# A change to a kernel

A Trainium2 kernel in Tile. Each change is traced through the code before it is run; then its result is given, and at the end why.

## The inputs

From the reference program:

~~~python
D_MODEL = 1024
BATCH = 1
SEQ = 512
DEPTH = 2
HG_HEADS = 4
HG_DK = 128
HG_DV = 128
HG_WIDTH = HG_HEADS * HG_DK
HG_CHUNK = 64
AT_HEADS = 8
AT_KV_HEADS = 2
AT_HEAD_DIM = 64
AT_WIDTH = AT_HEADS * AT_HEAD_DIM
AT_KV_WIDTH = AT_KV_HEADS * AT_HEAD_DIM
WINDOW = 128
ATT_BLOCK = 128
N_BRANCH = 2
D_FF = 2816
N_NORMS = 6
EPS = 1e-6
IN_SIZES = (HG_WIDTH, HG_WIDTH, HG_WIDTH, HG_WIDTH,
            AT_WIDTH, AT_KV_WIDTH, AT_KV_WIDTH, D_MODEL, D_MODEL)
D_IN = sum(IN_SIZES)
IN_SPLITS = tuple(int(v) for v in np.cumsum(IN_SIZES)[:-1])
D_BRANCH = 512
D_MIX = 3 * D_BRANCH
A_HEADS = 4
A_QK_DIM = 64
A_V_DIM = 2 * A_QK_DIM
A_QK_COLS = A_HEADS * 2 * A_QK_DIM
A_V_COLS = A_HEADS * A_V_DIM
B_HEADS = 4
B_QK_DIM = 64
B_V_DIM = 128
B_QK_COLS = B_HEADS * B_QK_DIM
B_V_COLS = B_HEADS * B_V_DIM
RET_CHUNK = 128
ROPE_BASE = 10000.0
C_GROUPS = 4
C_GROUP_DIM = D_BRANCH // C_GROUPS
POOL_WINDOWS = (2, 4, 8, 16)
NUM_BUCKETS = 32
MAX_DISTANCE = 128
Q_BLOCK = 128
def setup_inputs(seed=0):
    out = dict(first_inputs(seed))
    for name, value in second_inputs(seed + 1).items():
        if name != "x":
            out[name + "_2"] = value
    return out
def setup_inputs(seed=0):
    import zlib
    import numpy as np
    out = dict(_drawn_inputs(seed))
    spreads = {}
    factors = {'attn_sinks': 2.673, 'diff_subln_w_2': 5.914, 'pool_scale_2': 2.741, 'rel_bias_2': 5.241}
    for name, (base, spread) in spreads.items():
        noise = np.random.default_rng([zlib.crc32(name.encode()), seed]).standard_normal(out[name].shape)
        drawn = base * np.exp(spread * noise) if base else spread * noise
        out[name] = __import__('jax').numpy.asarray(drawn.astype(out[name].dtype))
    for name, factor in factors.items():
        out[name] = (out[name] * factor).astype(out[name].dtype)
    return out
~~~

## The kernel

This version passes the check below. Parts that the changes do not touch are left out, as marked.

~~~python
import math
from contextlib import ExitStack
import numpy as np
import concourse.bass as bass
import concourse.bacc as bacc
import concourse.tile as tile
from concourse import mybir
from concourse.bass_utils import run_bass_kernel_spmd
from concourse.masks import make_identity
F32 = mybir.dt.float32
F32R = mybir.dt.float32r
AF = mybir.ActivationFunctionType
ALU = mybir.AluOpType
AX = mybir.AxisListType
PSUM = bass.MemoryType.PSUM
DRAM = bass.MemoryType.DRAM
P = 128
T = 512
NT = T // P
KT = 8
EPS = 1e-6
NEG = 1e30
class K:
    pass
def setup(tc, ctx, a):
# ... lines 26 to 28 left out
    k.cp = ctx.enter_context(tc.tile_pool(name="cp", bufs=1))
    k.xp = ctx.enter_context(tc.tile_pool(name="xp", bufs=8))
    k.wp = ctx.enter_context(tc.tile_pool(name="wp", bufs=3))
    k.rp = ctx.enter_context(tc.tile_pool(name="rp", bufs=2))
    k.psA = ctx.enter_context(tc.tile_pool(name="psA", bufs=4, space=PSUM))
    k.psB = ctx.enter_context(tc.tile_pool(name="psB", bufs=4, space=PSUM))
    k.ident = k.cp.tile([P, P], F32, name="ident")
    make_identity(nc, k.ident)
    k.ones = k.cp.tile([P, P], F32, name="ones")
    nc.gpsimd.memset(k.ones, 1.0)
    k.onesr = k.cp.tile([P, P], F32R, name="onesr")
    nc.scalar.copy(k.onesr, k.ones)
    k.eps = k.cp.tile([P, 1], F32, name="eps")
    nc.gpsimd.memset(k.eps, EPS)
    return k
def load_gains(k):
    nc, a = k.nc, k.a
    rows = k.cp.tile([P, P], F32, name="grows")
# ... lines 47 to 60 left out
    pt = psm(k)
    nc.tensor.transpose(pt[:, :n], rows[:n], k.ident[:n, :n])
    k.gT = k.cp.tile([P, P], F32, name="gT")
    nc.vector.tensor_copy(k.gT[:, :n], pt[:, :n])
    k.gTh = k.cp.tile([P, P], F32, name="gTh")
    nc.vector.tensor_scalar(k.gTh[:, :n], k.gT[:, :n], 0.5, None, op0=ALU.mult)
def gains(k, name, idx, n, half=False):
    c = k.gcol[name] + idx * n
    return (k.gTh if half else k.gT)[:, c : c + n]
def psa(k):
    return k.psA.tile([P, T], F32, name="mm", tag="mm")
def psm(k):
    return k.psB.tile([P, T], F32, name="sm", tag="sm")
def mm3(nc, ps, lh, ll, rh, rl, start, stop):
    nc.tensor.matmul(ps, lh, rh, start=start, stop=False)
    nc.tensor.matmul(ps, lh, rl, start=False, stop=False)
    nc.tensor.matmul(ps, ll, rh, start=False, stop=stop)
def load(k, src, n, w=256):
    raw = k.wp.tile([P, 2048], F32, name="raw", tag="raw")
    v = raw[:, : n * w].rearrange("p (k c) -> p k c", k=n)
    k.nc.sync.dma_start(v, src.rearrange("(k p) c -> p k c", p=P))
    return v
def split(k, s):
    n, w = s.shape[1], s.shape[2]
    wh = k.wp.tile([P, 1024], F32R, name="wh", tag="wh")
    wl = k.wp.tile([P, 1024], F32R, name="wl", tag="wl")
    wh = wh[:, : n * w].rearrange("p (k c) -> p k c", k=n)
    wl = wl[:, : n * w].rearrange("p (k c) -> p k c", k=n)
    k.nc.scalar.copy(wh, s)
    k.nc.vector.tensor_tensor(wl, s, wh.bitcast(F32), op=ALU.subtract)
    return wh, wl
def proj(k, ps, w, x):
    wh, wl = w
    xh, xl = x
    n = len(xh)
    for i in range(n):
        mm3(k.nc, ps, wh[:, i], wl[:, i], xh[i], xl[i], i == 0, i == n - 1)
def tiles_of(k, wsrc, x):
    n = len(x[0])
    cols = wsrc.shape[1]
    w = 2048 // n
    for c0 in range(0, cols, w):
        cw = min(w, cols - c0)
        raw = load(k, wsrc[:, c0 : c0 + cw], n, cw)
        for m in range(cw // P):
            ws = split(k, raw[:, :, m * P : (m + 1) * P])
            ps = psa(k)
            proj(k, ps, ws, x)
            yield ps
def token_tiles(k, wsrc, x):
# ... lines 111 to 114 left out
    ps = [psa(k) for _ in range(NT)]
# ... lines 116 to 127 left out
def newacc(k):
    return k.rp.tile([P, T], F32, name="acc", tag="acc")
def accum(k, acc, src, first):
    nc = k.nc
    if first:
        nc.scalar.activation(acc, src, AF.Square)
        return
    sq = k.rp.tile([P, T], F32, name="sq", tag="sq")
    nc.scalar.activation(sq, src, AF.Square)
    nc.gpsimd.tensor_tensor(acc, acc, sq, op=ALU.add)
def stats(k, acc):
    nc = k.nc
    ps = psm(k)
    for j in range(NT):
        nc.tensor.matmul(ps[:, j : j + 1], acc[:, j * P : (j + 1) * P], k.ones[:, 0:1], start=True, stop=True)
    st = k.rp.tile([P, 2, NT], F32, name="st", tag="st")
    rs = k.rp.tile([P, NT], F32, name="rs", tag="rs")
    nc.scalar.activation(rs, ps[:, :NT], AF.Sqrt, scale=1.0 / (KT * P), bias=k.eps[:, 0:1])
    nc.vector.tensor_scalar(st[:, 0], ps[:, :NT], 1.0 / (KT * P), EPS, op0=ALU.mult, op1=ALU.add)
    nc.vector.reciprocal(rs, rs)
    nc.vector.tensor_tensor(st[:, 1], rs, rs, op=ALU.mult)
    nc.vector.scalar_tensor_tensor(st[:, 1], st[:, 1], -0.5, st[:, 0], op0=ALU.mult, op1=ALU.mult)
    nc.vector.scalar_tensor_tensor(rs, st[:, 1], 1.5, rs, op0=ALU.add, op1=ALU.mult)
    dg = k.rp.tile([P, NT, P], F32, name="dg", tag="dg", bufs=1)
    nc.vector.tensor_tensor(dg, k.ident.unsqueeze(1).to_broadcast([P, NT, P]),
                            rs.unsqueeze(2).to_broadcast([P, NT, P]), op=ALU.mult)
    pb = psm(k)
    nc.tensor.matmul(pb, k.ones, dg.rearrange("p a b -> p (a b)"), start=True, stop=True)
    r = k.rp.tile([P, T], F32, name="r", tag="r")
    nc.scalar.copy(r, pb)
    return rs, r
def xhl(k):
    return (k.xp.tile([P, T], F32R, name="xh", tag="xh"), k.xp.tile([P, T], F32R, name="xl", tag="xl"))
def hilo(k, h, l, src, scale=None):
    nc = k.nc
    if scale is None:
        nc.scalar.copy(h, src)
        nc.vector.tensor_tensor(l, src, h.bitcast(F32), op=ALU.subtract)
    else:
        nc.scalar.activation(h, src, AF.Copy, scale=scale)
        nc.vector.scalar_tensor_tensor(l, src, scale, h.bitcast(F32), op0=ALU.mult, op1=ALU.subtract)
def xupdate(k, x32, y, gc, r, gn):
    nc = k.nc
    hs, ls, acc = [], [], newacc(k)
# ... lines 172 to 182 left out
def load_x(k, x):
    nc = k.nc
    x32 = [k.xp.tile([P, T], F32, name="x32", tag="x32") for _ in range(KT)]
    with k.tc.tile_pool(name="xin", bufs=4) as xi:
        xs = []
        for j in range(NT):
            t = xi.tile([P, KT * P], F32, name="xin")
            nc.sync.dma_start(t, x[j * P : (j + 1) * P])
            xs.append(t)
        for i in range(KT):
            pt = psm(k)
# ... lines 194 to 197 left out
def ffn(k, ap, wg, wu, wd, x, r):
# ... lines 199 to 201 left out
    for ti, (m0, n) in enumerate([(0, 8), (8, 8), (16, 6)]):
        ah, al = [], []
        for mp in range(m0, m0 + n, 2):
            rg = load(k, wg[:, mp * P : mp * P + 256], KT)
            ru = load(k, wu[:, mp * P : mp * P + 256], KT)
            for m in range(2):
# ... lines 208 to 212 left out
                g1 = ap.tile([P, T], F32, name="g1", tag="g1", bufs=2)
                nc.vector.tensor_tensor(g1, psg, r, op=ALU.mult)
                nc.scalar.activation(g1, g1, AF.Silu)
                u1 = ap.tile([P, T], F32, name="u1", tag="u1", bufs=2)
                nc.vector.tensor_tensor(u1, psu, r, op=ALU.mult)
                nc.gpsimd.tensor_tensor(u1, u1, g1, op=ALU.mult)
                h = ap.tile([P, T], F32R, name="ah", tag="ah", bufs=8)
                l = ap.tile([P, T], F32R, name="al", tag="al", bufs=8)
# ... lines 221 to 223 left out
        for mp in range(0, KT, 2):
            rd = load(k, wd[m0 * P : (m0 + n) * P, mp * P : mp * P + 256], n)
            for m in range(2):
# ... lines 227 to 229 left out
                if ti == 0:
                    y[i] = ap.tile([P, T], F32, name="y", tag="y", bufs=KT)
# ... lines 232 to 237 left out
def ffn_block(k, x32, x, acc, l, wg, wu, wd, post, gn):
    with k.tc.tile_pool(name="ap", bufs=2) as ap:
        rs, r = stats(k, acc)
        y, yacc = ffn(k, ap, k.a[wg][l], k.a[wu][l], k.a[wd][l], x, r)
        _, r = stats(k, yacc)
        return xupdate(k, x32, y, gains(k, "norm_gains", l * 6 + post, KT, half=True), r, gn)
def gate2(k, tmp, ps, r):
    nc = k.nc
    t = tmp("gt")
    nc.vector.scalar_tensor_tensor(t, ps, 0.5, r, op0=ALU.mult, op1=ALU.mult)
    th = tmp("gth")
    nc.scalar.activation(th, t, AF.Tanh)
    return t, th
def head_norm(k, tmp, o):
    nc = k.nc
    sq = k.rp.tile([P, T], F32, name="sq", tag="sq")
    nc.scalar.activation(sq, o, AF.Square)
    h, l = tmp("hnh", F32R), tmp("hnl", F32R)
    hilo(k, h, l, sq)
    ps = psm(k)
    nc.tensor.matmul(ps, k.onesr, h, start=True, stop=False)
    nc.tensor.matmul(ps, k.onesr, l, start=False, stop=True)
    nc.scalar.activation(sq, ps, AF.Ln, scale=1.0 / P, bias=k.eps[:, 0:1])
    nc.scalar.activation(sq, sq, AF.Exp, scale=-0.5)
    return sq
def silu_gate(k, tmp, ps, r):
    t, th = gate2(k, tmp, ps, r)
    k.nc.vector.scalar_tensor_tensor(t, th, 1.0, t, op0=ALU.add, op1=ALU.mult)
    return t
def gated_norm(k, tmp, po, gcol, ps, r, oh, ol):
    nc = k.nc
    t = silu_gate(k, tmp, ps, r)
    n = head_norm(k, tmp, po)
    nc.gpsimd.tensor_tensor(po, po, n, op=ALU.mult)
    if gcol is None:
        nc.gpsimd.tensor_tensor(po, po, t, op=ALU.mult)
    else:
        nc.vector.scalar_tensor_tensor(po, po, gcol, t, op0=ALU.mult, op1=ALU.mult)
    hilo(k, oh, ol, po)
def maker(pool, bufs):
    return lambda name, dt=F32: pool.tile([P, T], dt, name=name, tag="tmp" + ("r" if dt is F32R else ""), bufs=bufs)
# ... lines 279 to 293 left out
def softplus_tail(k, t, src, bias=0.0):
    nc = k.nc
    if isinstance(bias, float):
        nc.scalar.activation(t, src, AF.Abs)
    else:
        nc.scalar.activation(t, src, AF.Identity, bias=bias)
        nc.scalar.activation(t, t, AF.Abs)
    nc.scalar.activation(t, t, AF.Exp, scale=-1.0)
    nc.scalar.activation(t, t, AF.Ln, bias=k.ones[:, 0:1])
    return t
def hgrn(k, x, rs, r, l, ox):
    nc, a, tc = k.nc, k.a, k.tc
    w = a["w_in"][l]
    with ExitStack() as st:
        p = st.enter_context(tc.tile_pool(name="hg", bufs=2))
        tmp = maker(p, 4)
        m = p.tile([P, 9 * P], F32R, name="cm", bufs=1)
        mk = p.tile([P, 8 * P], F32, name="cmk", bufs=1)
# ... lines 312 to 316 left out
        if l > 0:
            lb = p.tile([P, 6, 4], F32, name="lb", bufs=1)
            c1, L, n1, lnlb, lnoml = (lb[:, i] for i in (0, 1, 2, 3, 4))
            src = a["hgrn_lower_bounds"].rearrange("l (h p) -> (l h) p", p=P)
            hb = p.tile([8, P], F32, name="hb", bufs=1)
            nc.gpsimd.dma_start(hb, src)
            pt = psm(k)
            nc.tensor.transpose(pt[:, :8], hb, k.ident[:8, :8])
            nc.vector.tensor_copy(n1, pt[:, :4])
            nc.vector.tensor_tensor(c1, n1, pt[:, 4:8], op=ALU.subtract)
# ... lines 327 to 333 left out
        for j, ps in enumerate(token_tiles(k, w[:, 1024:1536], x)):
            t = p.tile([P, T], F32, name="v", bufs=NT)
# ... lines 336 to 339 left out
        for h in range(4):
            hs = slice(h * P, (h + 1) * P)
            z = tmp("z")
            nc.vector.tensor_tensor(z, next(fgen), r, op=ALU.mult)
            L = softplus_tail(k, tmp("L"), z)
            kT = p.tile([P, T], F32, name="kT")
# ... lines 346 to 351 left out
            if l > 0:
                L = softplus_tail(k, tmp("L"), z, c1[:, h : h + 1])
                nc.vector.tensor_scalar(z, z, c1[:, h : h + 1], 0.0, op0=ALU.add, op1=ALU.max)
                nc.vector.scalar_tensor_tensor(z, z, lnlb[:, h : h + 1], L, op0=ALU.add, op1=ALU.add)
            pt = psm(k)
            for c in range(NT):
                nc.tensor.transpose(pt[:, c * P : (c + 1) * P], z[:, c * P : (c + 1) * P], k.ident)
            gh = p.tile([P, T], F32R, name="gh")
            gl = p.tile([P, T], F32R, name="gl")
            hilo(k, gh, gl, pt)
            pt = psm(k)
            for c in range(NT - 1):
# ... lines 364 to 367 left out
            nc.scalar.activation(kdT[:, : 3 * P], pt[:, : 3 * P], AF.Exp)
            nc.vector.tensor_tensor(kdT[:, : 3 * P], kdT[:, : 3 * P], kT[:, : 3 * P], op=ALU.mult)
            pt = psm(k)
            for c in range(NT - 1):
                nc.tensor.transpose(pt[:, c * P : (c + 1) * P], kdT[:, c * P : (c + 1) * P], k.ident)
            kd = p.tile([P, 3 * P], F32, name="kd")
            nc.scalar.copy(kd, pt[:, : 3 * P])
            t, th = gate2(k, tmp, next(qgen), r)
            q = p.tile([P, T], F32, name="q")
            nc.vector.scalar_tensor_tensor(q, th, 1.0, t, op0=ALU.add, op1=ALU.mult)
            o = ox[h]
            state = None
            for c in range(NT):
                cs = slice(c * P, (c + 1) * P)
                e = p.tile([P, 8, P], F32, name="e", bufs=2)
                for b in range(2):
                    ps = psm(k)
                    nc.tensor.matmul(ps, gh[:, cs], m[:, b * T : (b + 1) * T], start=True, stop=False)
                    nc.tensor.matmul(ps, gl[:, cs], m[:, b * T : (b + 1) * T], start=False, stop=True)
                    nc.scalar.activation(e[:, b * 4 : b * 4 + 4].rearrange("p a b -> p (a b)"), ps, AF.Exp)
                kc, qc = kT[:, cs], q[:, cs]
                xl_ = p.tile([P, 7, P], F32, name="xl_")
                nc.vector.tensor_tensor(xl_, e[:, 0:7], kc.unsqueeze(1).to_broadcast([P, 7, P]), op=ALU.mult)
                if 0 < c < NT - 1:
                    gend = p.tile([P, 1], F32, name="gend")
                    nc.gpsimd.tensor_copy(gend, e[:, 7, P - 1 : P])
                nc.vector.tensor_tensor(e, e, qc.unsqueeze(1).to_broadcast([P, 8, P]), op=ALU.mult)
                sm = p.tile([P, 8, P], F32, name="sm_")
                for b in range(2):
                    ps = psm(k)
                    for i in range(4):
                        n = b * 4 + i
                        d = ps[:, i * P : (i + 1) * P]
                        if n < 7:
                            nc.tensor.matmul(d, xl_[:, n], e[:, n], start=True, stop=True)
                        else:
                            nc.tensor.matmul(d, kc, qc, start=True, stop=True)
                    nc.vector.tensor_tensor(sm[:, b * 4 : b * 4 + 4].rearrange("p a b -> p (a b)"), ps,
                                            mk[:, b * T : (b + 1) * T], op=ALU.mult)
                nc.gpsimd.tensor_tensor(sm[:, 0:4], sm[:, 0:4], sm[:, 4:8], op=ALU.add)
                nc.gpsimd.tensor_tensor(sm[:, 0:2], sm[:, 0:2], sm[:, 2:4], op=ALU.add)
                nc.gpsimd.tensor_tensor(sm[:, 0], sm[:, 0], sm[:, 1], op=ALU.add)
                ps = psm(k)
                nc.tensor.matmul(ps[:, :P], v[c][:, hs], sm[:, 0], start=True, stop=(c == 0))
                if c > 0:
                    nc.tensor.matmul(ps[:, :P], state, e[:, 7], start=False, stop=True)
                nc.scalar.copy(o[:, cs], ps[:, :P])
                if c < NT - 1:
                    ps = psm(k)
                    nc.tensor.matmul(ps[:, :P], kd[:, cs], v[c][:, hs], start=True, stop=True)
                    ns = p.tile([P, P], F32, name="ns", bufs=3)
                    if c == 0:
                        nc.scalar.copy(ns, ps[:, :P])
                    else:
                        nc.vector.scalar_tensor_tensor(ns, state, gend, ps[:, :P], op0=ALU.mult, op1=ALU.add)
                    state = ns
def attn_consts():
    d = (np.arange(P)[:, None] + P - np.arange(2 * P)[None, :]).astype(np.float32)
    return {"c_dm": np.where((d >= 0) & (d < P), d, np.float32(NEG))}
def window_attention(k, x, rs, r, l, oh, ol):
    nc, a, tc = k.nc, k.a, k.tc
    w = a["w_in"][l]
    H = 64
    with ExitStack() as st:
        p = st.enter_context(tc.tile_pool(name="at", bufs=2))
        dm = p.tile([P, 2 * P], F32, name="dm", bufs=1)
        nc.gpsimd.dma_start(dm, a["c_dm"])
        sink = p.tile([P, 8], F32, name="sink", bufs=1)
        src = a["attn_sinks"]
        nc.gpsimd.dma_start(sink, bass.AP(src.tensor, src.offset + l * 8, [[0, P], [1, 8]]))
        vh = p.tile([P, NT, P], F32R, name="vh", bufs=1)
        vl = p.tile([P, NT, P], F32R, name="vl", bufs=1)
        for j, ps in enumerate(token_tiles(k, w[:, 2688:2816], x)):
            hilo(k, vh[:, j], vl[:, j], ps, rs[:, j : j + 1])
        kh, kl = [], []
        for ps in tiles_of(k, w[:, 2560:2688], x):
            t = p.tile([P, T], F32, name="tq", bufs=1)
            nc.vector.tensor_tensor(t, ps, r, op=ALU.mult)
            for b in (0, 1):
                s = slice(b * H, b * H + H)
                o = slice(H - b * H, 2 * H - b * H)
                h_ = p.tile([P, T], F32R, name="kh", bufs=2)
                l_ = p.tile([P, T], F32R, name="kl", bufs=2)
# ... lines 451 to 457 left out
        for g in range(2):
            qs = []
            for i in range(2):
                t = p.tile([P, T], F32, name="tq", bufs=1)
                nc.vector.scalar_tensor_tensor(t, next(qgen), 0.125, r, op0=ALU.mult, op1=ALU.mult)
                for b in (0, 1):
                    s = slice(b * H, b * H + H)
                    o = slice(H - b * H, 2 * H - b * H)
                    qt = p.tile([P, T], F32R, name="qs", bufs=4)
# ... lines 467 to 469 left out
            for j in range(NT):
                k0 = 0 if j > 0 else P
                nk = 2 * P - k0
                s = p.tile([P, 4, 2 * P], F32, name="s")
                sv = s[:, :, k0:]
                for hp in range(2):
                    ps = psm(k)
# ... lines 477 to 485 left out
                sc = p.tile([P, 3, 4], F32, name="sc")
# ... lines 487 to 496 left out
                nc.vector.reciprocal(den, den)
                nc.vector.tensor_tensor(sv, sv, den.unsqueeze(2).to_broadcast([P, 4, nk]), op=ALU.mult)
                po = psm(k)
                blocks = [0, 1] if j > 0 else [1]
                for b in blocks:
                    pt = psm(k)
                    for i in range(4):
                        nc.tensor.transpose(pt[:, i * P : (i + 1) * P], s[:, i, b * P : (b + 1) * P], k.ident)
                    th = p.tile([P, T], F32R, name="pth")
                    tl = p.tile([P, T], F32R, name="ptl")
# ... lines 507 to 516 left out
def branch_gate(k, tmp, wb, o, wg, x, r, m, first):
    nc = k.nc
    for i, (pg, py) in enumerate(zip(tiles_of(k, wg, x), tiles_of(k, wb, o))):
        t, th = gate2(k, tmp, pg, r)
        if first:
            nc.vector.scalar_tensor_tensor(m[i], th, 1.0, py, op0=ALU.add, op1=ALU.mult)
        else:
            nc.vector.scalar_tensor_tensor(t, th, 1.0, py, op0=ALU.add, op1=ALU.mult)
            nc.vector.tensor_tensor(m[i], m[i], t, op=ALU.add)
def mixer1(k, x32, x, acc, l, gn):
# ... lines 527 to 529 left out
    with ExitStack() as st:
        p = st.enter_context(tc.tile_pool(name="m1", bufs=1, side="right"))
        parts = lambda t: [t[:, i] for i in range(4)]
        with tc.tile_pool(name="m1x", bufs=4) as px:
            ox = [px.tile([P, T], F32, name="ox") for _ in range(4)]
            hgrn(k, x, rs, r, l, ox)
            hh = p.tile([P, 4, T], F32R, name="hh")
            hl = p.tile([P, 4, T], F32R, name="hl")
            hg = gains(k, "hgrn_head_gain", l, 1)
            with tc.tile_pool(name="m1g", bufs=1) as pg:
# ... lines 540 to 542 left out
        pm = st.enter_context(tc.tile_pool(name="m1m", bufs=KT))
        m = [pm.tile([P, T], F32, name="m") for _ in range(KT)]
        with tc.tile_pool(name="m1a", bufs=1) as pa:
            tmp = maker(pa, 3)
            oh = pa.tile([P, 4, T], F32R, name="oh")
            ol = pa.tile([P, 4, T], F32R, name="ol")
# ... lines 549 to 559 left out
        for i, ps in enumerate(tiles_of(k, a["w_out"][l], (mh, ml))):
# ... lines 561 to 563 left out
        _, r = stats(k, yacc)
        return xupdate(k, x32, y, gains(k, "norm_gains", l * 6 + 3, KT), r, gn)
NB, HALF, MAXE, MAXD = 32, 16, 8, 128
SW = 896
POOLW = (2, 4, 8, 16)
# ... lines 569 to 591 left out
def bias_strips(k, dram):
    nc, a, tc = k.nc, k.a, k.tc
    with tc.tile_pool(name="bs", bufs=1) as p:
        oneh = p.tile([NB, 1024], F32, name="oneh")
        nc.gpsimd.dma_start(oneh, a["c_onehot"])
        rb = p.tile([NB, 4], F32, name="rb")
        nc.gpsimd.dma_start(rb, a["rel_bias_2"])
        flip = p.tile([P, P], F32, name="flip")
        nc.gpsimd.dma_start(flip, a["c_flip"])
        vec = p.tile([4, 1024], F32, name="vec")
        for b in range(2):
            ps = psm(k)
            nc.tensor.matmul(ps[:4], rb, oneh[:, b * T : (b + 1) * T], start=True, stop=True)
            nc.scalar.copy(vec[:, b * T : (b + 1) * T], ps[:4])
        vd = dram.tile([4, 1024], F32, name="vd")
        nc.gpsimd.dma_start(vd, vec)
        out = dram.tile([4, P, SW], F32, name="strips")
        for h in range(4):
            hk = p.tile([P, SW], F32, name="hk", bufs=2)
            nc.gpsimd.dma_start(hk, bass.AP(vd.tensor, vd.offset + h * 1024, [[1, P], [1, SW]]))
            t = p.tile([P, SW], F32, name="strip", bufs=2)
            for b in range(2):
                ps = psm(k)
                nc.tensor.matmul(ps[:, : SW // 2], flip, hk[:, b * 448 : b * 448 + 448], start=True, stop=True)
                nc.scalar.copy(t[:, b * 448 : b * 448 + 448], ps[:, :448])
            nc.gpsimd.dma_start(out[h], t)
    return out
def branch_out(k, pool, wo, o, x32):
    nc = k.nc
    for i, ps in enumerate(tiles_of(k, wo, o)):
        nc.vector.tensor_tensor(x32[i], x32[i], ps, op=ALU.add)
def diff_attention(k, x, rs, r, l, strips, x32):
    nc, a, tc = k.nc, k.a, k.tc
    w = a["w_in_2"][l]
    H = 64
    lam_init = 0.8 - 0.6 * math.exp(-0.3 * l)
    with ExitStack() as st:
        p = st.enter_context(tc.tile_pool(name="da", bufs=2))
        tmp = maker(p, 2)
        dl = p.tile([P, 4, H], F32, name="dl", bufs=1)
        src = a["diff_lambda_2"]
        nc.gpsimd.dma_start(dl, bass.AP(src.tensor, src.offset + l * 4 * H, [[0, P], [H, 4], [1, H]]))
        lam = p.tile([P, 4], F32, name="lam", bufs=1)
# ... lines 635 to 639 left out
        gcol = p.tile([P, 1], F32, name="gcol", bufs=1)
        nc.vector.tensor_scalar(gcol, gains(k, "diff_subln_w_2", l, 1), 1.0 - lam_init, None, op0=ALU.mult)
        vh = p.tile([P, NT, T], F32R, name="vh", bufs=1)
        vl = p.tile([P, NT, T], F32R, name="vl", bufs=1)
        for j, ps in enumerate(token_tiles(k, w[:, 1024:1536], x)):
# ... lines 645 to 647 left out
        for h, (pq, pk) in enumerate(zip(tiles_of(k, w[:, 0:512], x), tiles_of(k, w[:, 512:1024], x))):
            qs, kh, kl = [], [], []
            strip = p.tile([P, SW], F32, name="strip")
            nc.gpsimd.dma_start(strip, strips[h])
            t = p.tile([P, T], F32, name="tq", bufs=1)
            nc.vector.scalar_tensor_tensor(t, pq, 0.125, r, op0=ALU.mult, op1=ALU.mult)
            for b in (0, 1):
                s = slice(b * H, b * H + H)
                o = slice(H - b * H, 2 * H - b * H)
                qt = p.tile([P, T], F32R, name="qs", bufs=3)
# ... lines 658 to 660 left out
            t = p.tile([P, T], F32, name="tq", bufs=1)
            nc.vector.tensor_tensor(t, pk, r, op=ALU.mult)
            for b in (0, 1):
                s = slice(b * H, b * H + H)
                o = slice(H - b * H, 2 * H - b * H)
                h_ = p.tile([P, T], F32R, name="kh", bufs=3)
                l_ = p.tile([P, T], F32R, name="kl", bufs=3)
# ... lines 668 to 673 left out
            th = p.tile([P, NT, T], F32R, name="th", bufs=1)
            tl = p.tile([P, NT, T], F32R, name="tl", bufs=1)
            for j in range(NT):
                sc = p.tile([P, 4], F32, name="sc", bufs=4)
                es = []
                for b in range(2):
                    ps = psm(k)
                    nc.tensor.matmul(ps, qs[b][:, j * P : (j + 1) * P], kh[b], start=True, stop=False)
                    nc.tensor.matmul(ps, qs[b][:, j * P : (j + 1) * P], kl[b], start=False, stop=True)
                    e = p.tile([P, T], F32, name="e%d" % b, bufs=2 - b)
# ... lines 684 to 691 left out
                nc.vector.tensor_scalar(es[1], es[1], sc[:, 3:4], None, op0=ALU.mult)
                nc.vector.scalar_tensor_tensor(es[0], es[0], sc[:, 2:3], es[1], op0=ALU.mult, op1=ALU.subtract)
                pt = psm(k)
                for i in range(NT):
# ... lines 696 to 698 left out
            po = psm(k)
# ... lines 700 to 702 left out
            o = p.tile([P, T], F32, name="o")
            nc.scalar.copy(o, po)
            pg = next(gate)
            oh = p.tile([P, T], F32R, name="oh", bufs=4)
            ol = p.tile([P, T], F32R, name="ol", bufs=4)
# ... lines 708 to 711 left out
def retention(k, x, rs, r, l, x32):
    nc, a, tc = k.nc, k.a, k.tc
    w = a["w_in_2"][l]
    H = 64
    with ExitStack() as st:
        p = st.enter_context(tc.tile_pool(name="re", bufs=2))
        tmp = maker(p, 2)
        cos = p.tile([P, T], F32, name="cos", bufs=1)
        sin = p.tile([P, T], F32, name="sin", bufs=1)
        swap = p.tile([P, P], F32, name="swap", bufs=1)
        rel = p.tile([P, SW], F32, name="rel", bufs=1)
# ... lines 723 to 726 left out
        lg = p.tile([P, 8], F32, name="lg", bufs=1)
        src = a["ret_decay_logit_2"]
        nc.gpsimd.dma_start(lg, bass.AP(src.tensor, src.offset + l * 8, [[0, P], [1, 8]]))
        tail = softplus_tail(k, p.tile([P, 8], F32, name="lgt", bufs=1), lg)
        nc.vector.scalar_tensor_tensor(lg, lg, 0.0, tail, op0=ALU.min, op1=ALU.subtract)
        nc.vector.tensor_scalar(lg[:, 4:8], lg[:, 4:8], -1.0, None, op0=ALU.mult)
        vh = p.tile([P, NT, T], F32R, name="vh", bufs=1)
        vl = p.tile([P, NT, T], F32R, name="vl", bufs=1)
        for j, ps in enumerate(token_tiles(k, w[:, 2560:3072], x)):
# ... lines 736 to 740 left out
        for hp in range(2):
            rot = []
            for gen, sc in ((tq, 1.0), (tk, 0.125)):
                t = p.tile([P, T], F32, name="t")
                nc.vector.scalar_tensor_tensor(t, next(gen), sc, r, op0=ALU.mult, op1=ALU.mult)
                ps = psm(k)
                nc.tensor.matmul(ps, swap, t, start=True, stop=True)
                t2 = p.tile([P, T], F32, name="t2")
# ... lines 749 to 752 left out
            for b in (0, 1):
# ... lines 754 to 756 left out
                ks = p.tile([P, T], F32R, name="ks")
                qh = p.tile([P, T], F32R, name="qh")
                ql = p.tile([P, T], F32R, name="ql")
# ... lines 760 to 765 left out
                d = p.tile([P, SW], F32, name="d")
                d2 = p.tile([P, SW], F32, name="d2", bufs=1)
# ... lines 768 to 771 left out
                po = psm(k)
                for i in range(NT):
                    ps = psm(k)
# ... lines 775 to 777 left out
                    t = p.tile([P, T], F32, name="wt")
                    nc.vector.tensor_tensor(t, ps, d[:, c0 : c0 + T], op=ALU.mult)
                    th = p.tile([P, T], F32R, name="wth")
                    tl = p.tile([P, T], F32R, name="wtl")
# ... lines 782 to 784 left out
                t = p.tile([P, T], F32, name="o")
                nc.scalar.copy(t, po)
                oh = p.tile([P, T], F32R, name="oh", bufs=4)
                ol = p.tile([P, T], F32R, name="ol", bufs=4)
# ... lines 789 to 792 left out
def pooling(k, x, r, l, x32):
    nc, a, tc = k.nc, k.a, k.tc
    w = a["w_in_2"][l]
    PAD = 16
    with ExitStack() as st:
        p = st.enter_context(tc.tile_pool(name="po", bufs=2))
        tmp = maker(p, 2)
        cnt = p.tile([P, 4, T], F32, name="cnt", bufs=1)
        src = a["c_cnt"]
        nc.gpsimd.dma_start(cnt, bass.AP(src.tensor, src.offset, [[0, P], [T, 4], [1, T]]))
        pw = p.tile([P, 4, P], F32, name="pw", bufs=1)
# ... lines 804 to 807 left out
        for g, (pu, pg) in enumerate(zip(tiles_of(k, w[:, 3584:4096], x), tiles_of(k, w[:, 4096:4608], x))):
            v = POOLW[g]
            u = p.tile([P, T + 2 * PAD], F32, name="u")
# ... lines 811 to 814 left out
            while n < v:
                nx = p.tile([P, T + 2 * PAD], F32, name="pa")
# ... lines 817 to 820 left out
            t = p.tile([P, T], F32, name="pt")
            nc.gpsimd.tensor_tensor(t, cur[:, s0 : s0 + T], cnt[:, g], op=ALU.mult)
            nc.gpsimd.tensor_tensor(t, t, u[:, PAD : PAD + T], op=ALU.subtract)
            h_ = p.tile([P, T], F32R, name="ph")
            l_ = p.tile([P, T], F32R, name="pl")
            hilo(k, h_, l_, t)
            ps = psm(k)
            mm3(nc, ps, pwh[:, g], pwl[:, g], h_, l_, True, True)
            gt = silu_gate(k, tmp, pg, r)
            o = p.tile([P, T], F32, name="o")
            nc.vector.scalar_tensor_tensor(o, ps, pscale[:, g : g + 1], gt, op0=ALU.mult, op1=ALU.mult)
            oh = p.tile([P, T], F32R, name="oh", bufs=4)
            ol = p.tile([P, T], F32R, name="ol", bufs=4)
# ... lines 834 to 837 left out
def mixer2(k, x32, x, acc, l, gn, strips):
    rs, r = stats(k, acc)
    diff_attention(k, x, rs, r, l, strips, x32)
    retention(k, x, rs, r, l, x32)
    pooling(k, x, r, l, x32)
    return xupdate(k, x32, None, None, None, gn)
def final(k, x32, acc, out):
    nc, a, tc = k.nc, k.a, k.tc
    rs, r = stats(k, acc)
    with tc.tile_pool(name="fin", bufs=2) as p:
        fw = p.tile([P, KT * P], F32, name="fw", bufs=1)
        src = a["final_norm_w_2"]
        nc.gpsimd.dma_start(fw, bass.AP(src.tensor, src.offset, [[0, P], [1, KT * P]]))
        for j in range(NT):
            o = p.tile([P, KT * P], F32, name="o")
            for b in range(2):
                ps = psm(k)
# ... lines 855 to 859 left out
def consts():
    return {**hgrn_consts(), **attn_consts(), **mixer2_consts()}
def build(tc, a, out):
    with ExitStack() as ctx:
        k = setup(tc, ctx, a)
        dram = ctx.enter_context(tc.tile_pool(name="dr", bufs=1, space=DRAM))
# ... lines 866 to 879 left out
def kernel(**inputs):
# ... lines 881 to 884 left out
    for name, v in arrs.items():
        arrays[f"in_{name}"] = v
        aps[name] = nc.dram_tensor(f"in_{name}", v.shape, mybir.dt.from_np(v.dtype), kind="ExternalInput").ap()
    aps["x"] = aps["x"].rearrange("b s d -> (b s) d")
    out = nc.dram_tensor("out_0", (1, T, KT * P), F32, kind="ExternalOutput").ap()
# ... lines 890 to 894 left out
~~~

## The check

Each version is built for the chip and then run in the instruction-level simulator with its race detector on. The run must end, and the outputs must be finite and agree with the reference within bounds. A version can fail by a data race, a semaphore race, a deadlock, NaN or inf, wrong values, a read of memory that it has not written, or a refusal by the build. The simulator fills memory that was never written with NaN and refuses most reads of bytes that still belong to an earlier tile. Tile gives a tile its slot at its first write; tiles of one tag take their slots in the order in which the code first writes them, while other ready work may be reordered; a deadlock over slots is found when the kernel is built. The race detector takes semaphore waits and drains, with what follows from them, as order. Queue order serves between TensorE's matmuls and transposes, except in the row-tile case below; on another engine it does not order a compute instruction's write after an earlier compute instruction's read, whatever the distance. It also counts as data races, when nothing orders them, two engines on one PSUM bank and 32-partition quadrant, reads included; two matmuls from different row tiles of one tiling mode into one bank and quadrant; and two Pool instructions in which different Q7 cores both read or both write the same 16 partitions, the cores being counted from each operand's start partition. A wait on an engine's compute instruction covers its earlier compute instructions. Most reads of SBUF or PSUM bytes last written under another tensor's name are refused, padding included.

## Change 1, to the kernel above

~~~diff
--- before.py
+++ after.py
@@ -30,8 +30,7 @@
     k.xp = ctx.enter_context(tc.tile_pool(name="xp", bufs=8))
     k.wp = ctx.enter_context(tc.tile_pool(name="wp", bufs=3))
     k.rp = ctx.enter_context(tc.tile_pool(name="rp", bufs=2))
-    k.psA = ctx.enter_context(tc.tile_pool(name="psA", bufs=4, space=PSUM))
-    k.psB = ctx.enter_context(tc.tile_pool(name="psB", bufs=4, space=PSUM))
+    k.ps = ctx.enter_context(tc.tile_pool(name="ps", bufs=1, space=PSUM))
     k.ident = k.cp.tile([P, P], F32, name="ident")
     make_identity(nc, k.ident)
     k.ones = k.cp.tile([P, P], F32, name="ones")
@@ -58,7 +57,7 @@
         nc.sync.dma_start(rows[n : n + c], src)
         k.gcol[name] = n
         n += c
-    pt = psm(k)
+    pt = bank(k, "sm")
     nc.tensor.transpose(pt[:, :n], rows[:n], k.ident[:n, :n])
     k.gT = k.cp.tile([P, P], F32, name="gT")
     nc.vector.tensor_copy(k.gT[:, :n], pt[:, :n])
@@ -67,10 +66,11 @@
 def gains(k, name, idx, n, half=False):
     c = k.gcol[name] + idx * n
     return (k.gTh if half else k.gT)[:, c : c + n]
+BANKS = {"mm": 3, "d": 2, "s": 2, "sm": 1}
+def bank(k, tag):
+    return k.ps.tile([P, T], F32, name=tag, tag=tag, bufs=BANKS[tag])
 def psa(k):
-    return k.psA.tile([P, T], F32, name="mm", tag="mm")
-def psm(k):
-    return k.psB.tile([P, T], F32, name="sm", tag="sm")
+    return bank(k, "mm")
 def mm3(nc, ps, lh, ll, rh, rl, start, stop):
     nc.tensor.matmul(ps, lh, rh, start=start, stop=False)
     nc.tensor.matmul(ps, lh, rl, start=False, stop=False)
@@ -112,7 +112,7 @@
     xh, xl = x
     w = wsrc.shape[1]
     kw = 1024 // w
-    ps = [psa(k) for _ in range(NT)]
+    ps = [psa(k) for _ in range(NT - 1)] + [bank(k, "sm")]
     for c in range(0, KT, 2 * kw):
         n = min(2 * kw, KT - c)
         raw = load(k, wsrc[c * P : (c + n) * P], n, w)
@@ -137,7 +137,7 @@
     nc.gpsimd.tensor_tensor(acc, acc, sq, op=ALU.add)
 def stats(k, acc):
     nc = k.nc
-    ps = psm(k)
+    ps = bank(k, "sm")
     for j in range(NT):
         nc.tensor.matmul(ps[:, j : j + 1], acc[:, j * P : (j + 1) * P], k.ones[:, 0:1], start=True, stop=True)
     st = k.rp.tile([P, 2, NT], F32, name="st", tag="st")
@@ -151,7 +151,7 @@
     dg = k.rp.tile([P, NT, P], F32, name="dg", tag="dg", bufs=1)
     nc.vector.tensor_tensor(dg, k.ident.unsqueeze(1).to_broadcast([P, NT, P]),
                             rs.unsqueeze(2).to_broadcast([P, NT, P]), op=ALU.mult)
-    pb = psm(k)
+    pb = bank(k, "sm")
     nc.tensor.matmul(pb, k.ones, dg.rearrange("p a b -> p (a b)"), start=True, stop=True)
     r = k.rp.tile([P, T], F32, name="r", tag="r")
     nc.scalar.copy(r, pb)
@@ -190,7 +190,7 @@
             nc.sync.dma_start(t, x[j * P : (j + 1) * P])
             xs.append(t)
         for i in range(KT):
-            pt = psm(k)
+            pt = bank(k, "s")
             for j in range(NT):
                 nc.tensor.transpose(pt[:, j * P : (j + 1) * P], xs[j][:, i * P : (i + 1) * P], k.ident)
             nc.vector.tensor_copy(x32[i], pt)
@@ -254,7 +254,7 @@
     nc.scalar.activation(sq, o, AF.Square)
     h, l = tmp("hnh", F32R), tmp("hnl", F32R)
     hilo(k, h, l, sq)
-    ps = psm(k)
+    ps = bank(k, "d")
     nc.tensor.matmul(ps, k.onesr, h, start=True, stop=False)
     nc.tensor.matmul(ps, k.onesr, l, start=False, stop=True)
     nc.scalar.activation(sq, ps, AF.Ln, scale=1.0 / P, bias=k.eps[:, 0:1])
@@ -320,7 +320,7 @@
             src = a["hgrn_lower_bounds"].rearrange("l (h p) -> (l h) p", p=P)
             hb = p.tile([8, P], F32, name="hb", bufs=1)
             nc.gpsimd.dma_start(hb, src)
-            pt = psm(k)
+            pt = bank(k, "sm")
             nc.tensor.transpose(pt[:, :8], hb, k.ident[:8, :8])
             nc.vector.tensor_copy(n1, pt[:, :4])
             nc.vector.tensor_tensor(c1, n1, pt[:, 4:8], op=ALU.subtract)
@@ -337,8 +337,8 @@
             v.append(t)
         fgen = tiles_of(k, w[:, 512:1024], x)
         qgen = tiles_of(k, w[:, 0:512], x)
-        for h in range(4):
-            hs = slice(h * P, (h + 1) * P)
+        heads = [None] * 4
+        def prologue(h):
             z = tmp("z")
             nc.vector.tensor_tensor(z, next(fgen), r, op=ALU.mult)
             L = softplus_tail(k, tmp("L"), z)
@@ -353,13 +353,13 @@
                 L = softplus_tail(k, tmp("L"), z, c1[:, h : h + 1])
                 nc.vector.tensor_scalar(z, z, c1[:, h : h + 1], 0.0, op0=ALU.add, op1=ALU.max)
                 nc.vector.scalar_tensor_tensor(z, z, lnlb[:, h : h + 1], L, op0=ALU.add, op1=ALU.add)
-            pt = psm(k)
+            pt = bank(k, "sm")
             for c in range(NT):
                 nc.tensor.transpose(pt[:, c * P : (c + 1) * P], z[:, c * P : (c + 1) * P], k.ident)
             gh = p.tile([P, T], F32R, name="gh")
             gl = p.tile([P, T], F32R, name="gl")
             hilo(k, gh, gl, pt)
-            pt = psm(k)
+            pt = bank(k, "sm")
             for c in range(NT - 1):
                 cs = slice(c * P, (c + 1) * P)
                 nc.tensor.matmul(pt[:, cs], gh[:, cs], m[:, 8 * P :], start=True, stop=False)
@@ -367,7 +367,7 @@
             kdT = tmp("kdT")
             nc.scalar.activation(kdT[:, : 3 * P], pt[:, : 3 * P], AF.Exp)
             nc.vector.tensor_tensor(kdT[:, : 3 * P], kdT[:, : 3 * P], kT[:, : 3 * P], op=ALU.mult)
-            pt = psm(k)
+            pt = bank(k, "sm")
             for c in range(NT - 1):
                 nc.tensor.transpose(pt[:, c * P : (c + 1) * P], kdT[:, c * P : (c + 1) * P], k.ident)
             kd = p.tile([P, 3 * P], F32, name="kd")
@@ -375,52 +375,77 @@
             t, th = gate2(k, tmp, next(qgen), r)
             q = p.tile([P, T], F32, name="q")
             nc.vector.scalar_tensor_tensor(q, th, 1.0, t, op0=ALU.add, op1=ALU.mult)
-            o = ox[h]
-            state = None
-            for c in range(NT):
-                cs = slice(c * P, (c + 1) * P)
-                e = p.tile([P, 8, P], F32, name="e", bufs=2)
-                for b in range(2):
-                    ps = psm(k)
-                    nc.tensor.matmul(ps, gh[:, cs], m[:, b * T : (b + 1) * T], start=True, stop=False)
-                    nc.tensor.matmul(ps, gl[:, cs], m[:, b * T : (b + 1) * T], start=False, stop=True)
-                    nc.scalar.activation(e[:, b * 4 : b * 4 + 4].rearrange("p a b -> p (a b)"), ps, AF.Exp)
-                kc, qc = kT[:, cs], q[:, cs]
-                xl_ = p.tile([P, 7, P], F32, name="xl_")
-                nc.vector.tensor_tensor(xl_, e[:, 0:7], kc.unsqueeze(1).to_broadcast([P, 7, P]), op=ALU.mult)
-                if 0 < c < NT - 1:
-                    gend = p.tile([P, 1], F32, name="gend")
-                    nc.gpsimd.tensor_copy(gend, e[:, 7, P - 1 : P])
-                nc.vector.tensor_tensor(e, e, qc.unsqueeze(1).to_broadcast([P, 8, P]), op=ALU.mult)
-                sm = p.tile([P, 8, P], F32, name="sm_")
-                for b in range(2):
-                    ps = psm(k)
-                    for i in range(4):
-                        n = b * 4 + i
-                        d = ps[:, i * P : (i + 1) * P]
-                        if n < 7:
-                            nc.tensor.matmul(d, xl_[:, n], e[:, n], start=True, stop=True)
-                        else:
-                            nc.tensor.matmul(d, kc, qc, start=True, stop=True)
-                    nc.vector.tensor_tensor(sm[:, b * 4 : b * 4 + 4].rearrange("p a b -> p (a b)"), ps,
-                                            mk[:, b * T : (b + 1) * T], op=ALU.mult)
-                nc.gpsimd.tensor_tensor(sm[:, 0:4], sm[:, 0:4], sm[:, 4:8], op=ALU.add)
-                nc.gpsimd.tensor_tensor(sm[:, 0:2], sm[:, 0:2], sm[:, 2:4], op=ALU.add)
-                nc.gpsimd.tensor_tensor(sm[:, 0], sm[:, 0], sm[:, 1], op=ALU.add)
-                ps = psm(k)
-                nc.tensor.matmul(ps[:, :P], v[c][:, hs], sm[:, 0], start=True, stop=(c == 0))
-                if c > 0:
-                    nc.tensor.matmul(ps[:, :P], state, e[:, 7], start=False, stop=True)
-                nc.scalar.copy(o[:, cs], ps[:, :P])
-                if c < NT - 1:
-                    ps = psm(k)
-                    nc.tensor.matmul(ps[:, :P], kd[:, cs], v[c][:, hs], start=True, stop=True)
-                    ns = p.tile([P, P], F32, name="ns", bufs=3)
-                    if c == 0:
-                        nc.scalar.copy(ns, ps[:, :P])
+            heads[h] = (gh, gl, kT, kd, q)
+        es, xs, gends, states = {}, {}, {}, {}
+        def decays(h, c):
+            gh, gl = heads[h][:2]
+            cs = slice(c * P, (c + 1) * P)
+            e = p.tile([P, 8, P], F32, name="e", bufs=3)
+            for b in range(2):
+                ps = bank(k, "d")
+                nc.tensor.matmul(ps, gh[:, cs], m[:, b * T : (b + 1) * T], start=True, stop=False)
+                nc.tensor.matmul(ps, gl[:, cs], m[:, b * T : (b + 1) * T], start=False, stop=True)
+                nc.scalar.activation(e[:, b * 4 : b * 4 + 4].rearrange("p a b -> p (a b)"), ps, AF.Exp)
+            es[h, c] = e
+        def scale(h, c):
+            kT, kd, q = heads[h][2:]
+            cs = slice(c * P, (c + 1) * P)
+            e = es[h, c]
+            xk = p.tile([P, 7, P], F32, name="xk")
+            nc.vector.tensor_tensor(xk, e[:, 0:7], kT[:, cs].unsqueeze(1).to_broadcast([P, 7, P]), op=ALU.mult)
+            if 0 < c < NT - 1:
+                gends[h, c] = p.tile([P, 1], F32, name="gend", bufs=3)
+                nc.gpsimd.tensor_copy(gends[h, c], e[:, 7, P - 1 : P])
+            nc.vector.tensor_tensor(e, e, q[:, cs].unsqueeze(1).to_broadcast([P, 8, P]), op=ALU.mult)
+            xs[h, c] = xk
+        sms = {}
+        def scores(h, c):
+            kT, kd, q = heads[h][2:]
+            cs = slice(c * P, (c + 1) * P)
+            e, xk = es[h, c], xs[h, c]
+            sm = p.tile([P, 8, P], F32, name="scores")
+            for b in range(2):
+                ps = bank(k, "s")
+                for i in range(4):
+                    n = b * 4 + i
+                    d = ps[:, i * P : (i + 1) * P]
+                    if n < 7:
+                        nc.tensor.matmul(d, xk[:, n], e[:, n], start=True, stop=True)
                     else:
-                        nc.vector.scalar_tensor_tensor(ns, state, gend, ps[:, :P], op0=ALU.mult, op1=ALU.add)
-                    state = ns
+                        nc.tensor.matmul(d, kT[:, cs], q[:, cs], start=True, stop=True)
+                nc.vector.tensor_tensor(sm[:, b * 4 : b * 4 + 4].rearrange("p a b -> p (a b)"), ps,
+                                        mk[:, b * T : (b + 1) * T], op=ALU.mult)
+            nc.gpsimd.tensor_tensor(sm[:, 0:4], sm[:, 0:4], sm[:, 4:8], op=ALU.add)
+            nc.gpsimd.tensor_tensor(sm[:, 0:2], sm[:, 0:2], sm[:, 2:4], op=ALU.add)
+            nc.gpsimd.tensor_tensor(sm[:, 0], sm[:, 0], sm[:, 1], op=ALU.add)
+            sms[h, c] = sm
+        def outputs(h, c):
+            gh, gl, kT, kd, q = heads[h]
+            cs, hs = slice(c * P, (c + 1) * P), slice(h * P, (h + 1) * P)
+            state = states.get(h)
+            ps = bank(k, "sm")
+            nc.tensor.matmul(ps[:, :P], v[c][:, hs], sms[h, c][:, 0], start=True, stop=(c == 0))
+            if c > 0:
+                nc.tensor.matmul(ps[:, :P], state, es[h, c][:, 7], start=False, stop=True)
+            nc.scalar.copy(ox[h][:, cs], ps[:, :P])
+            if c < NT - 1:
+                ps = bank(k, "sm")
+                nc.tensor.matmul(ps[:, :P], kd[:, cs], v[c][:, hs], start=True, stop=True)
+                ns = p.tile([P, P], F32, name="ns", bufs=3)
+                if c == 0:
+                    nc.scalar.copy(ns, ps[:, :P])
+                else:
+                    nc.vector.scalar_tensor_tensor(ns, state, gends[h, c], ps[:, :P], op0=ALU.mult, op1=ALU.add)
+                states[h] = ns
+        units = [(h, c) for h in range(4) for c in range(NT)]
+        stages = (decays, scale, scores, outputs)
+        prologue(0)
+        for i in range(len(units) + 3):
+            if i % NT == 0 and i // NT + 1 < 4:
+                prologue(i // NT + 1)
+            for n, f in reversed(list(enumerate(stages))):
+                if 0 <= i - n < len(units):
+                    f(*units[i - n])
 def attn_consts():
     d = (np.arange(P)[:, None] + P - np.arange(2 * P)[None, :]).astype(np.float32)
     return {"c_dm": np.where((d >= 0) & (d < P), d, np.float32(NEG))}
@@ -473,7 +498,7 @@
                 s = p.tile([P, 4, 2 * P], F32, name="s")
                 sv = s[:, :, k0:]
                 for hp in range(2):
-                    ps = psm(k)
+                    ps = bank(k, "s")
                     for i in range(2):
                         h = hp * 2 + i
                         o = ps[:, i * 2 * P : i * 2 * P + nk]
@@ -496,10 +521,10 @@
                 nc.vector.tensor_tensor(den, den, es, op=ALU.add)
                 nc.vector.reciprocal(den, den)
                 nc.vector.tensor_tensor(sv, sv, den.unsqueeze(2).to_broadcast([P, 4, nk]), op=ALU.mult)
-                po = psm(k)
+                po = bank(k, "sm")
                 blocks = [0, 1] if j > 0 else [1]
                 for b in blocks:
-                    pt = psm(k)
+                    pt = bank(k, "d")
                     for i in range(4):
                         nc.tensor.transpose(pt[:, i * P : (i + 1) * P], s[:, i, b * P : (b + 1) * P], k.ident)
                     th = p.tile([P, T], F32R, name="pth")
@@ -528,11 +553,11 @@
     w = a["w_in"][l]
     rs, r = stats(k, acc)
     with ExitStack() as st:
-        p = st.enter_context(tc.tile_pool(name="m1", bufs=1, side="right"))
         parts = lambda t: [t[:, i] for i in range(4)]
         with tc.tile_pool(name="m1x", bufs=4) as px:
             ox = [px.tile([P, T], F32, name="ox") for _ in range(4)]
             hgrn(k, x, rs, r, l, ox)
+            p = st.enter_context(tc.tile_pool(name="m1", bufs=1, side="right"))
             hh = p.tile([P, 4, T], F32R, name="hh")
             hl = p.tile([P, 4, T], F32R, name="hl")
             hg = gains(k, "hgrn_head_gain", l, 1)
@@ -600,7 +625,7 @@
         nc.gpsimd.dma_start(flip, a["c_flip"])
         vec = p.tile([4, 1024], F32, name="vec")
         for b in range(2):
-            ps = psm(k)
+            ps = bank(k, "d")
             nc.tensor.matmul(ps[:4], rb, oneh[:, b * T : (b + 1) * T], start=True, stop=True)
             nc.scalar.copy(vec[:, b * T : (b + 1) * T], ps[:4])
         vd = dram.tile([4, 1024], F32, name="vd")
@@ -611,7 +636,7 @@
             nc.gpsimd.dma_start(hk, bass.AP(vd.tensor, vd.offset + h * 1024, [[1, P], [1, SW]]))
             t = p.tile([P, SW], F32, name="strip", bufs=2)
             for b in range(2):
-                ps = psm(k)
+                ps = bank(k, "d")
                 nc.tensor.matmul(ps[:, : SW // 2], flip, hk[:, b * 448 : b * 448 + 448], start=True, stop=True)
                 nc.scalar.copy(t[:, b * 448 : b * 448 + 448], ps[:, :448])
             nc.gpsimd.dma_start(out[h], t)
@@ -677,7 +702,7 @@
                 sc = p.tile([P, 4], F32, name="sc", bufs=4)
                 es = []
                 for b in range(2):
-                    ps = psm(k)
+                    ps = bank(k, "s")
                     nc.tensor.matmul(ps, qs[b][:, j * P : (j + 1) * P], kh[b], start=True, stop=False)
                     nc.tensor.matmul(ps, qs[b][:, j * P : (j + 1) * P], kl[b], start=False, stop=True)
                     e = p.tile([P, T], F32, name="e%d" % b, bufs=2 - b)
@@ -691,12 +716,12 @@
                 nc.vector.tensor_tensor(sc[:, 3:4], sc[:, 3:4], lam[:, 2:3], op=ALU.mult)
                 nc.vector.tensor_scalar(es[1], es[1], sc[:, 3:4], None, op0=ALU.mult)
                 nc.vector.scalar_tensor_tensor(es[0], es[0], sc[:, 2:3], es[1], op0=ALU.mult, op1=ALU.subtract)
-                pt = psm(k)
+                pt = bank(k, "d")
                 for i in range(NT):
                     nc.tensor.transpose(pt[:, i * P : (i + 1) * P], es[0][:, i * P : (i + 1) * P], k.ident)
                 pv = pt.rearrange("p (a b) -> p a b", a=NT)
                 hilo(k, th[:, :, j * P : (j + 1) * P], tl[:, :, j * P : (j + 1) * P], pv)
-            po = psm(k)
+            po = bank(k, "sm")
             for i in range(NT):
                 vs = slice(h * P, (h + 1) * P)
                 mm3(nc, po, vh[:, i, vs], vl[:, i, vs], th[:, i], tl[:, i], i == 0, i == NT - 1)
@@ -743,7 +768,7 @@
             for gen, sc in ((tq, 1.0), (tk, 0.125)):
                 t = p.tile([P, T], F32, name="t")
                 nc.vector.scalar_tensor_tensor(t, next(gen), sc, r, op0=ALU.mult, op1=ALU.mult)
-                ps = psm(k)
+                ps = bank(k, "d")
                 nc.tensor.matmul(ps, swap, t, start=True, stop=True)
                 t2 = p.tile([P, T], F32, name="t2")
                 nc.vector.tensor_tensor(t2, ps, sin, op=ALU.mult)
@@ -769,9 +794,9 @@
                 nc.vector.tensor_scalar(d2, rel, 0.0, lg[:, 4 + h : 5 + h], op0=ALU.min, op1=ALU.mult)
                 nc.gpsimd.tensor_tensor(d, d, d2, op=ALU.add)
                 nc.scalar.activation(d, d, AF.Exp)
-                po = psm(k)
+                po = bank(k, "sm")
                 for i in range(NT):
-                    ps = psm(k)
+                    ps = bank(k, "s")
                     nc.tensor.matmul(ps, ks[:, i * P : (i + 1) * P], qh, start=True, stop=False)
                     nc.tensor.matmul(ps, ks[:, i * P : (i + 1) * P], ql, start=False, stop=True)
                     c0 = 384 - i * P
@@ -824,7 +849,7 @@
             h_ = p.tile([P, T], F32R, name="ph")
             l_ = p.tile([P, T], F32R, name="pl")
             hilo(k, h_, l_, t)
-            ps = psm(k)
+            ps = bank(k, "sm")
             mm3(nc, ps, pwh[:, g], pwl[:, g], h_, l_, True, True)
             gt = silu_gate(k, tmp, pg, r)
             o = p.tile([P, T], F32, name="o")
@@ -851,7 +876,7 @@
         for j in range(NT):
             o = p.tile([P, KT * P], F32, name="o")
             for b in range(2):
-                ps = psm(k)
+                ps = bank(k, "d")
                 for i in range(4):
                     nc.tensor.transpose(ps[:, i * P : (i + 1) * P], x32[b * 4 + i][:, j * P : (j + 1) * P], k.ident)
                 nc.vector.scalar_tensor_tensor(o[:, b * T : (b + 1) * T], ps, rs[:, j : j + 1],
~~~

### Trace

1. Hunks in order.
- setup: pools psA (4) and psB (4) become one PSUM pool `ps`.
- load_gains, stats, load_x, head_norm, the lower-bound transpose: each bank gets a named tag.
- `BANKS = {"mm": 3, "d": 2, "s": 2, "sm": 1}`; `bank` replaces `psm`; psa takes "mm".
- token_tiles: three "mm" tiles plus one "sm".
- hgrn: the head loop becomes `prologue(h)` and four stages run over 16 (head, chunk) units, skewed by one each; `e` bufs 2 to 3, `gend` to 3, `xl_` renamed `xk`, `sm_` renamed `scores`.
- window_attention, bias_strips, diff_attention, retention, pooling, final: tags only.
- mixer1: pool "m1" is opened after hgrn returns.

2. Bank total. 3 + 2 + 2 + 1 = 8 tiles of [P, 512] fp32, each 2 KiB per partition, one bank. The Trainium skill's PSUM page gives 8 banks per partition, so the space is used exactly. The pool's `bufs=1` is overridden by `bufs=BANKS[tag]`.

3. token_tiles. Does the fourth tile, on "sm", block anything? The four accumulations are open together on three "mm" banks and the one "sm" bank. Window attention's consumer `hilo(k, vh[:, j], vl[:, j], ps, ...)` asks for no bank, and in hgrn the loop over `token_tiles` has ended before `prologue(0)`. The inner lines are left out. Nothing printed asks for another "sm" while the fourth tile waits to be read.

4. stats. `ps = bank(k, "sm")` is read by Sqrt and by the `st[:, 0]` instruction, and then `pb = bank(k, "sm")` is written. The second tile depends on the first through rs and dg, and both readers of the first come before it without needing pb. One slot is enough.

5. "sm" held across a loop. Window attention's `po` holds the only "sm" bank while `pt = bank(k, "d")` is used for the transposes. In retention `po` holds "sm" and the inner tiles are "s". In diff_attention the score tiles are "s", the transposes "d", and `po` comes after them. head_norm there uses "d". None needs a second "sm" inside.

6. hgrn loop, by hand. `prologue(0)` runs first. At i = 0, `i // NT + 1` = 1, so `prologue(1)` runs, then decays(0,0). At i = 1: scale(0,0), decays(0,1). At i = 2: scores(0,0), scale(0,1), decays(0,2). At i = 3: outputs(0,0), scores(0,1), scale(0,2), decays(0,3). At i = 4: `prologue(2)` first, then outputs(0,1), scores(0,2), scale(0,3), decays(1,0). At i = 5: outputs(0,2), scores(0,3), scale(1,0), decays(1,1). At i = 6: outputs(0,3). `prologue(3)` comes at i = 8. The last trip is i = 18, with outputs(3,3) only.

7. Per-chunk slots. `e` has 3: decays(0,3) at i = 3 wants the slot of e(0,0), last read by scores(0,0) at i = 2 (outputs reads `es` only for c > 0). In general decays at i wants e of unit i-3, whose outputs call is earlier in the same trip because the stages run reversed. `xk` has 2: scale at i writes unit i-1, and unit i-3 was read by scores at i-1. `scores` has 2: scores at i writes unit i-2, and unit i-4 was read by outputs at i-1. These counts suffice provided that outputs can run in its turn.

8. Per-head slots. gh, gl, kT, kd, q are made in pool "hg" with `bufs=2` and no bufs of their own, as in `kd = p.tile([P, 3 * P], F32, name="kd")`. Two heads fit. `prologue(2)` at i = 4 makes the third tile of each tag and so needs head 0's slots. Is head 0 finished by then? gh and gl of head 0 are read only by decays(0,0) to decays(0,3), done in code by i = 3, so they close. kd of head 0 is read by
`nc.tensor.matmul(ps[:, :P], kd[:, cs], v[c][:, hs], start=True, stop=True)`
for c = 0, 1, 2, that is, in outputs(0,0) at i = 3, (0,1) at i = 4 and (0,2) at i = 5. Two of the reads stand after `prologue(2)` in the code. kT and q of head 0 are likewise still wanted by scale(0,3) at i = 4 and scores(0,3) at i = 5.

9. Late reads alone need not stop the kernel, since other ready work may be reordered ahead of a write that lacks a slot. The question is whether outputs(0,1) and outputs(0,2) can go ahead of head 2's kd. outputs begins with `ps = bank(k, "sm")` and, for c < 3, takes another "sm". That tag has one slot, and its tiles are first written in code order. `prologue(2)` writes three "sm" tiles first: the transposes of z, the matmuls with `m[:, 8 * P :]`, and the transposes of kdT. So the "sm" tiles of outputs(0,1) and outputs(0,2) come after all three.

10. Following the third of these tiles. It is filled by `nc.tensor.transpose(pt[:, c * P : (c + 1) * P], kdT[...], k.ident)` and read by `nc.scalar.copy(kd, pt[:, : 3 * P])`. That copy is the first write of head 2's kd. The wait chain is:
- kd(2) needs the slot of kd(0), which is released after outputs(0,2) reads it.
- outputs(0,2) writes an "sm" tile, which needs the one bank after prologue(2)'s third tile.
- That third tile is released only after the copy into kd(2).
The copy waits for outputs(0,2), and outputs(0,2) waits for the copy. Reordering cannot break the cycle, because "sm" has one bank and fixed order.

11. Does kT stop it sooner? kT(2) needs kT(0), read by scores(0,3). scores(0,3) needs the `scores` slot of unit (0,1), freed by outputs(0,1), which again stands behind the prologue's "sm" tiles. The third of those needs kdT, formed by multiplying by `kT[:, : 3 * P]` of head 2. This is a second cycle through the same bank. The lines that fill kT are left out, but step 10 does not rest on them.

12. Could a slot come from elsewhere? In the old code each head's chunks ended before the next head's prologue, so kd(0) was dead before kd(2). Here the skew leaves outputs two units behind at the head boundary. The single prologue ahead and the skew together need three live heads of kd for trips 4 and 5, against two slots.

13. Remaining places, briefly. GpSimd copies `gends[h, c]` from SBUF, and no Pool operand is in PSUM. gend with 3 slots is written for c = 1, 2 only, and read at outputs two trips later; at most two are live. states and `ns` with 3 slots are serial per head. Moving "m1" after hgrn lowers the space in use during hgrn, while `e` adds 4 KiB per partition. hh, hl are still made before use. The renamed tiles are written under their new names before they are read.

14. Weighing. The slot cycle of step 10 arises at i = 4 in the first hgrn call, on every schedule, and rests only on printed lines. It would be found when the kernel is built, ahead of anything about values or races. No other fault was found. The forecast is a deadlock over the kd slot and the single "sm" bank.

Verdict before the run: it deadlocks (chance of passing: 4 in 100).

### Result

The version deadlocked.

~~~text
DeadlockException: Deadlock detected!
Tile e_3182 (needed by I-3186, InstActivation from kernel.py::388) is waiting for a slot of tag 'e' (without tag= or offset=, a tile's tag is its name) of pool 'hg' (bufs=3); all of that tag's slots are held by e_2976, e_3006, e_3043.
Tile d_3219 (needed by I-3220, InstMatmult from kernel.py::386) is waiting for a slot of tag 'd' (without tag= or offset=, a tile's tag is its name) of pool 'ps' (bufs=2); all of that tag's slots are held by d_3183, d_3187.
Tile scores_3199 (needed by I-3205, InstTensorTensor from kernel.py::416) is waiting for a slot of tag 'scores' (without tag= or offset=, a tile's tag is its name) of pool 'hg' (bufs=2); all of that tag's slots are held by scores_3022, scores_3163.
Tile sm_3155 (needed by I-3156, InstMatmult from kernel.py::427) is waiting for a slot of tag 'sm' (without tag= or offset=, a tile's tag is its name) of pool 'ps' (bufs=1); all of that tag's slots are held by sm_3112.
Tile kd_3116 (needed by I-3117, InstTensorCopy from kernel.py::374) is waiting for a slot of tag 'kd' (without tag= or offset=, a tile's tag is its name) of pool 'hg' (bufs=2); all of that tag's slots are held by kd_2826, kd_2927.
Tile kT_3333 (needed by I-3334, InstTensorScalarPtr from kernel.py::346) is waiting for a slot of tag 'kT' (without tag= or offset=, a tile's tag is its name) of pool 'hg' (bufs=2); all of that tag's slots are held by kT_2900, kT_3089.
Tile mm_3853 (needed by I-3854, InstMatmult from kernel.py::75) is waiting for a slot of tag 'mm' (without tag= or offset=, a tile's tag is its name) of pool 'ps' (bufs=3); all of that tag's slots are held by mm_3366, mm_3753, mm_3802.
Tile wh_4090 (needed by I-4092, InstTensorCopy from kernel.py::89) is waiting for a slot of tag 'wh' (without tag= or offset=, a tile's tag is its name) of pool 'wp' (bufs=3); all of that tag's slots are held by wh_3849, wh_3898, wh_3980.
[cut]
~~~

## Trying a fix

Step 10 found this cycle. In the message, which is cut, kd_3116 (I-3117, line 374) waits on kd_2826 and kd_2927; sm_3155 (I-3156, line 427) waits on sm_3112. Calling the next prologue at `i % NT == 2` puts it after the old head's kd, kT and q reads.

~~~diff
--- before.py
+++ after.py
@@ -442,5 +442,5 @@
         prologue(0)
         for i in range(len(units) + 3):
-            if i % NT == 0 and i // NT + 1 < 4:
+            if i % NT == 2 and i // NT + 1 < 4:
                 prologue(i // NT + 1)
             for n, f in reversed(list(enumerate(stages))):
~~~

Prologues 1, 2 and 3 now come at i = 2, 6 and 10. Head 0's last kd, kT and q reads are at i = 5 and decays(2,0) is at i = 8, so two slots serve and code order itself satisfies every printed slot count. No buffer is added. What remains is the SBUF total, with `e` at three slots, and a fault in left-out lines that the deadlock hid; both look unlikely. Chance of passing: 88 in 100.

The patched version passed the check.

The pass bears out the cause and shows that SBUF still fits; the patched version was not run on a chip. The patch cures the fault for the check and adds no order beyond the moved calls. It keeps the skewed stages and separate banks, but gives up part of the lookahead: prologues 1, 2 and 3 come two trips before their head's first `decays`, where the change had four.

## Why change 1 failed

The deciding rule comes from the check's statement: a tile takes its slot at its first write, and tiles of one tag are first written in code order. Reordering therefore cannot lift the output stage's "sm" tiles over the prologue's. Before the change, each head's four chunks ended before the next head's prologue began, so two slots and the shared bank order never met in a cycle.

On a chip. The build stops while the instructions are being ordered, so no program exists and nothing reaches a chip.

The trace in hindsight. The forecast was right, and step 10 decided it. Step 11 is false in "This is a second cycle": a `scores` slot is taken only by the mask multiply (I-3205 is a tensor_tensor), so the score matmuls reading kT(0) can run first into the two "s" banks. The message agrees: `kT_3333`, likely head 3, waits while `kT_2900` and `kT_3089`, likely heads 1 and 2, hold slots, so head 2 got its kT. Step 12's "two units behind" should be three: outputs runs at i - 3. Step 8 is false in "read only by" for gh: prologue(0) also reads it in its matmuls with `m[:, 8 * P :]`, but those reads come earlier, so its conclusion stands. Step 11 also leaned on left-out kT lines; step 10 did not.

To carry over. When a loop is software-pipelined and a prologue for a later head moves ahead of the stages, find for each tag that both use the last trip that reads the tile whose slot the prologue needs. If that read comes later in code than the prologue, check whether it, or work it depends on, needs a slot of another tag that the prologue writes first and cannot release until its own blocked write is done.
